# A change to a kernel

A Trainium2 kernel in raw Bass. Each change is traced through the code before it is run; then its result is given, and at the end why.

## The inputs

From the reference program:

~~~python
D_MODEL = 1024
BATCH = 1
SEQ = 256
DEPTH = 1
CHUNK = 64
Q_BLOCK = 128
MEM_LEN = 256
MEM_HEADS = 4
MEM_DIM = D_MODEL // MEM_HEADS
FOX_DIM = 64
FOX_W = D_MODEL // 4
FOX_HEADS = FOX_W // FOX_DIM
DIFF_QK_DIM = 32
DIFF_V_DIM = 2 * DIFF_QK_DIM
DIFF_W = D_MODEL // 4
DIFF_HEADS = DIFF_W // DIFF_V_DIM
HGRN_DIM = 128
HGRN_W = D_MODEL - FOX_W - DIFF_W
HGRN_HEADS = HGRN_W // HGRN_DIM
MIX_W = FOX_W + DIFF_W + HGRN_W
IN_SIZES = (FOX_W, FOX_W, FOX_W, FOX_HEADS, DIFF_W, DIFF_W, DIFF_W, HGRN_W, HGRN_W, HGRN_W, HGRN_W)
IN_W = sum(IN_SIZES)
N_EXPERTS = 16
N_GROUPS = 4
EXPERTS_PER_GROUP = N_EXPERTS // N_GROUPS
TOP_K = 2
EXPERT_FF = D_MODEL // 2
ALPHA = (2 * DEPTH) ** 0.25
BETA = (8 * DEPTH) ** -0.25
LN_EPS = 1e-5
DEPTH_2 = 2
HEAD_DIM = 64
N_SLOTS = D_MODEL // HEAD_DIM
A_HEADS = 8
A_LATENT = 128
IDX_HEADS = 8
IDX_DIM = 64
A_TOPK_MAX = 256
B_HEADS = 8
B_KV_HEADS = 2
B_WINDOW = 128
C_HEADS = 16
C_KV_HEADS = 2
CMP_BLOCK = 32
CMP_STRIDE = 16
SLC_BLOCK = 64
def setup_inputs(seed=0):
    out = dict(first_inputs(seed))
    for name, value in second_inputs(seed + 1).items():
        if name != "x":
            out[name + "_2"] = value
    return out
def setup_inputs(seed=0):
    import zlib
    import numpy as np
    out = dict(_drawn_inputs(seed))
    spreads = {}
    factors = {'lam_k2': 8.0,
     'diff_norm_g': 2.829,
     'hgrn_norm_g': 3.123,
     'ev_ckv_gain_2': 8.0,
     'ev_sinks_2': 64.0,
     'od_pe_k_2': 27.071,
     'od_pe_v_2': 4.287}
    for name, (base, spread) in spreads.items():
        noise = np.random.default_rng([zlib.crc32(name.encode()), seed]).standard_normal(out[name].shape)
        drawn = base * np.exp(spread * noise) if base else spread * noise
        out[name] = jnp.asarray(drawn.astype(out[name].dtype))
    for name, factor in factors.items():
        out[name] = (out[name] * factor).astype(out[name].dtype)
    return out
~~~

## The kernel

This version passes the check below. Parts that the changes do not touch are left out, as marked.

~~~python
import math
from contextlib import ExitStack
import numpy as np
import concourse.bass as bass
from concourse import mybir
ALU = mybir.AluOpType
ACT = mybir.ActivationFunctionType
AX = mybir.AxisListType
F32 = mybir.dt.float32
R32 = mybir.dt.float32r
P = 128
T = 256
TT = T // P
D = 1024
KT = D // P
COLS = 256
RING = 6
RAW = 4
SLOT = KT * COLS
# ... lines 20 to 65 left out
    at, off = {}, 0
    for name, a in parts:
        at[name] = (off, a.shape[1])
# ... lines 69 to 86 left out
class Layer:
    def __init__(self, name, names, group, n_exp, ff, split):
        self.name, self.names, self.group, self.split = name, names, group, split
        self.slots, self.units, self.per = SLOTS // group, n_exp // group, ff // WIDE
        self.n = self.units * self.per
        self.rounds = T // self.slots
        self.ring = RING * group
        self.every = list(range(6 * group))
# ... lines 95 to 98 left out
    def nth(self, members, r, n, i, where="in"):
        c = members.index(i) + 1
        if where != "first":
            c -= sum(m >= 4 * self.group for m in members)
        if where == "last":
            c -= sum(m < 4 * self.group for m in members)
        return r * (self.n * len(members)) + n * len(members) + c
    def slot(self, i, where="in"):
        return i - 4 * self.group if where == "last" else i % RING
    def landing(self, r, n, i, where="in"):
# ... lines 109 to 116 left out
    def adds(self, r, u, k):
# ... lines 118 to 126 left out
        self.eng, self.sem, self.n = eng, sem, 0
# ... lines 128 to 132 left out
def two_block_kernel(nc, I, out):
    ctx = ExitStack()
    with ctx:
        def sb(name, shape):
            return ctx.enter_context(nc.sbuf_tensor(name, shape, F32))[tuple(slice(None) for _ in shape)]
        def sb_rounded(name, shape):
            everything = tuple(slice(None) for _ in shape)
            with nc.sbuf_tensor(name + "_rounded", shape, F32) as same:
                rounded = same[everything]
            return sb(name, shape), rounded
        def sem(name):
            return ctx.enter_context(nc.semaphore(name))
        ring, ring_r = sb_rounded("ring", [P, RING, SLOT])
# ... lines 146 to 226 left out
        mem_tok = yT[:].rearrange("p a b -> p (a b)").rearrange("p (a b) -> p a b", a=TT)
# ... lines 228 to 295 left out
        crowded = ctx.enter_context(nc.sbuf_tensor("crowded", [P, 2], mybir.dt.int32))
        g3 = sb("g3", [P, TT, 48])
        F = [ctx.enter_context(nc.psum_tensor(f"psF{i}", [P, 512], F32)) for i in range(4)]
# ... lines 299 to 305 stand in the diff
        consts_in, params_in, table_in = sem("consts_in"), sem("params_in"), sem("table_in")
        late_params_in = sem("late_params_in")
# ... lines 308 to 334 left out
        layers = {"moe1": Layer("moe1", ("w1", "w3", "w2"), 2, E1, FF1, False),
                  "moe2": Layer("moe2", ("moe_w_gate_2", "moe_w_up_2", "moe_w_down_2"), 1, E2, FF2, True)}
# ... lines 337 to 343 stand in the diff
        chunks = []
        freed = {}
        landed = [0] * RING
        ready_at = {}
        slot_of, held_before, holder = {}, {}, [None] * RING
        splits, split_no, hi_slot, hi_before = [], {}, {}, {}
# ... lines 350 to 353 left out
        def chunk(src, kt=KT, w=COLS, split=False):
# ... lines 355 to 372 left out
        units = []
        adds = []
        turned_by_halves = []
        def unit(stage, kind, args, dest, func=ACT.Copy, scale=1.0):
# ... lines 377 to 382 left out
        def span(stage):
            n = [i for i, u in enumerate(units) if u[0] == stage]
            return n[0], n[-1] + 1
# ... lines 386 to 395 left out
        def transposes(stage, src, dst, norm=None, rest=None):
# ... lines 397 to 410 left out
        def project(stage, kind, x, src, dest, c0, n, func=ACT.Copy, scale=1.0, plain=0):
# ... lines 412 to 415 left out
        def residual(stage, src, kt=KT):
# ... lines 417 to 476 left out
        def tiles(stage, first, n=4):
# ... lines 478 to 572 left out
        def attention(stage, items):
# ... lines 574 to 584 left out
            while m < len(maps):
                two = maps[m]["v"].shape[2] == 64
# ... lines 587 to 641 left out
        attention("mix3", [([nsa_maps(j)[branch] for branch in range(2) for j in (2 * a, 2 * a + 1)], yT[:, a, :])
                           for a in range(8)])
# ... lines 644 to 659 left out
        def halves_after(no, x):
            end = next(e for e in part_end if x < e)
            got = []
            for c in splits[no:]:
                if c >= end or any(b is not None and b > x for b in (held_before[c], hi_before[c])):
                    break
                got.append(c)
            return got
# ... lines 668 to 681 left out
        G, U, Y, Z = F[0], F[1], B[0:2], [F[2], F[3], B[2], B[3]]
        def experts_loop(fori, layer, unit):
            unit(0, True, False)
            if layer.per == 1:
                for u in range(1, layer.units - 1):
                    unit(u, False, False)
            else:
# ... lines 689 to 697 stand in the diff
                        one_round(again)
                else:
                    with eng.Fori(1, layer.rounds) as again:
                        one_round(again)
# ... lines 702 to 709 stand in the diff
                    sp.wait_ge(*freed[held_before[c]])
                for row, n, at, src in pieces:
                    _, a, w = src.shape
                    sp.dma_start(ring[row:row + n, slot_of[c], at:at + a * w].rearrange("p (a n) -> p a n", a=a),
                                 src).then_inc(w_in[slot_of[c]], 16)
# ... lines 715 to 718 left out
            def load_part(w, e, c, part, slot, landed_):
                kt = KT if part < 2 else 2
# ... lines 721 to 723 left out
            def load_dense(first, steps, before, views):
                def step(c, par, g, peeled):
                    for part, w in enumerate(views):
                        if peeled:
                            sp.wait_ge(*freed[held_before[first + 3 * par + part]])
                        elif part < 2:
                            sp.wait_ge(gu_ready, g * 2 - 2)
                        else:
                            sp.wait_ge(y_ready, g * 4 - 4)
# ... lines 733 to 748 left out
            def load_round(layer, views, r):
# ... lines 750 to 764 left out
                def load(u, s, n, i, where):
# ... lines 766 to 770 left out
                    if where == "last":
                        sp.wait_ge(layer.q["used"], layer.nth(layer.every, r, layer.n - 1, slot))
                    elif not first_use:
                        d, j = layer.before({"first": 0, "second": 1}.get(where), i)
                        prev = "first" if where == "first" or where == "second" and d < 0 else "in"
                        sp.wait_ge(layer.q["used"], layer.nth(layer.every, r, n + d, j, prev))
                    elif isinstance(r, int) and r == 0:
                        sp.wait_ge(*freed[held_before[layer.first + i % RING]])
# ... lines 779 to 796 left out
                if not (isinstance(r, int) and r == 0):
                    sp.wait_ge(layer.q["used"], r * (layer.n * len(layer.every)))
                experts_loop(nc.sync.Fori, layer, unit)
                down(layer.units - 1, layer.per - 1, layer.n, "last")
            def load_routed(layer):
                views = routed_views(layer)
                load_round(layer, views, 0)
                sp.wait_ge(counted, 1 if layer.name == "moe1" else 2)
# ... lines 805 to 811 stand in the diff
            at = RAW
            for name in ("moe1", "dense", "moe2"):
# ... lines 814 to 816 left out
                if name == "dense":
                    _, steps, before = phases["dense"]
# ... lines 819 to 825 left out
            for t in range(TT):
                sp.wait_ge(ln_done, 10 + t)
                sp.dma_start(out[0, P * t:P * t + P, :], h[:, t]).then_inc(out_stored, 16)
            sp.wait_ge(out_stored, 16 * TT)
        @block.gpsimd
        def _(pool):
            pool.wait_ge(w_in[3], 16)
            for cut in (slice(0, EYE.start), slice(EYE.stop, CONST_WIDE.shape[1])):
                pool.dma_start(cw[:, cut], I["const_wide"][:, cut]).then_inc(consts_in, 16)
# ... lines 835 to 906 left out
            first, steps, _ = phases["dense"]
            def low_down(i, par):
                pool.wait_ge(dense_hi_down, i * 2 + (par + 1))
                slot, quarter = 3 * par + 2, SLOT // 4
                for a in range(4):
                    cut = slice(quarter * a, quarter * a + quarter)
# ... lines 913 to 936 left out
        def _(pe):
            mm = nc.tensor.matmul
            def weights(c):
                pe.wait_ge(w_in[slot_of[c]], ready_at[c])
                _, kt, w = chunks[c]
# ... lines 942 to 957 left out
            def split_weights(c):
                pe.wait_ge(weights_low, split_no[c] + 1)
                _, kt, w = chunks[c]
# ... lines 961 to 965 left out
            def emit(u):
                stage, kind, args, dest, _, _ = units[u]
# ... lines 968 to 974 left out
                if kind == "T" and args[1] in split_no and u in behind_norm:
                    whi, wlo = split_weights(args[1])
                    for a in input_pairs[of][1]:
                        for j in range(2):
                            cols = slice(P * j, P * j + P)
                            for k in (2 * a, 2 * a + 1):
                                pair_ready(of, k)
                                first, last_ = k == 2 * input_pairs[of][1][0], k == 2 * input_pairs[of][1][-1] + 1
                                last = product(bank[:, T * j:T * j + T], whi[:, k, cols], wlo[:, k, cols], x_hi_[:, k, :],
                                               x_lo_[:, k, :], first and j == 0, last_, True)
                elif kind == "T" and args[1] in split_no:
                    whi, wlo = split_weights(args[1])
                    for j in range(2):
                        cols = slice(P * j, P * j + P)
# ... lines 989 to 1000 left out
                elif kind == "T":
                    x, c, kt, w, _, _ = args
# ... lines 1003 to 1007 left out
                elif kind == "tok":
                    x, c, kt, w, c0, n = args
# ... lines 1010 to 1016 left out
                elif kind == "dup":
                    x, c, kt, w, c0, groups_ = args
# ... lines 1019 to 1024 left out
                elif kind == "tr":
                    src, j0, _ = args
# ... lines 1027 to 1061 left out
                elif kind == "sumsq":
                    lhs, sq, _ = args
# ... lines 1064 to 1111 left out
            def run(stage):
                for u in range(*span(stage)):
                    emit(u)
# ... lines 1115 to 1117 left out
            def turn_normed(norm):
                u0 = turned_by_halves[norm][1]
                for t in range(TT):
                    pe.wait_ge(normed_half, 3 * norm + t + 1)
                    for u in range(u0, u0 + 4):
# ... lines 1123 to 1126 left out
                        src, j0, _ = units[u][2]
# ... lines 1128 to 1132 left out
            def add(stage, early=0):
                a0, a1 = add_span(stage)
                ks = [2 * pair_ + b for pair_ in input_pairs[stage][1] for b in range(2)]
                def some(a, mine):
                    _, c, _, _ = adds[a]
# ... lines 1138 to 1264 left out
            def expert_steps(name):
                first, steps, before = phases[name]
                def gate_up(i, par, more):
                    for f in range(2):
                        n = 2 * (before + par) + f
                        pe.wait_ge(hid_ready, i * 4 + (n + 1))
                        for part in range(2):
# ... lines 1272 to 1274 left out
                            for k in range(KT):
                                cols = slice(P * f, P * f + P)
# ... lines 1277 to 1281 left out
                def down(i, par):
# ... lines 1283 to 1286 left out
                    for j in range(4):
                        t, c = j // 2, j % 2
                        pe.wait_ge(y_added, i * 8 + (4 * s + j + 1))
                        for f in range(2):
                            n, rows, cols = (2 * s + f) % 4, slice(P * t, P * t + P), slice(512 * c, 512 * c + 512)
                            last = product(B[j][:, :], hid_hi[:, n, rows], hid_lo[:, n, rows], hi[:, f, cols],
                                           lo[:, f, cols], f == 0, f == 1)
                        last.then_inc(y_ready, 1)
                per_step_pair(nc.tensor.Fori, steps, gate_up, down)
                pe.wait_ge(y_added, 4 * (before + steps) + CREDIT)
# ... lines 1297 to 1303 stand in the diff
                    return slice(layer.slots * g, layer.slots * g + layer.slots)
                def chunk(n, i, where):
                    if not layer.split:
                        place = layer.place(n, i)
                        slot = place % layer.ring
                        pe.wait_ge(q["w_in"][slot], (r * layer.n + (place // layer.ring + 1)) * 16)
                        return (raw(slot),)
                    slot = layer.slot(i, where)
                    pe.wait_ge(q["low_dve"], layer.nth(layer.every, r, n, i, where))
# ... lines 1313 to 1316 left out
                def gate_up(n, part, j, where):
                    bank, ws = (G, U)[part], weights_of(n, 2 * part + j, where, 4)
                    for k in range(4):
                        kk, first_, last_ = 4 * j + k, j == 0 and k == 0, j == 1 and k == 3
                        for g in range(group):
# ... lines 1322 to 1324 left out
                            else:
                                ins = mm(bank[rows(g), :], xgT[:, kk, rows(g)], ws[g][0][:, k, :], start=first_, stop=last_)
                            if k == 3:
                                ins.then_inc(q["used"], 1)
                def down(u, s, n, where, next_rows=None):
                    pe.wait_ge(q["turned_dve" if layer.split else "turned_act"], steps_done + n)
                    if s == 0:
                        past(q["y_dve"], 2 * units_done + 2 * u)
                    for j in range(2):
# ... lines 1334 to 1342 stand in the diff
                                        ins = product(Y[c][:, :], hiddenT_hi[:, ff, :], hiddenT_lo[:, ff, :],
                                                      ws[g][0][:, f, cols], ws[g][1][:, f, cols], first_, last_)
                                    else:
                                        ins = mm(Y[c][rows(g), :], hiddenT[:, ff, rows(g)], ws[g][0][:, f, cols],
# ... lines 1347 to 1352 stand in the diff
                        ins = nc.tensor.transpose(Z[0][:, P * f:P * f + P], hidden_tok[:, P * f:P * f + P], eye)
                    ins.then_inc(q["turned"], 1)
                def gather(u, spare):
                    buf = u % 3 if per == 1 else 0
                    pe.wait_ge(q["picked"], units_done + u + 1)
                    if spare is not None:
                        pe.wait_ge(q["added"], spare)
                    halves_h = (h_hi, h_lo_of[layer.name])
                    for a in range(2):
                        cols = slice(512 * a, 512 * a + 512)
# ... lines 1363 to 1367 left out
                def turn_rows(u):
                    rows_ = xg_rows1 if per == 1 else xg_rows2
                    for a in range(2):
                        pe.wait_ge(q["rows_saved"], (units_done + u) * 2 + 2)
                        for k in range(4):
                            kk = 4 * a + k
                            cols = slice(kk, None, KT) if per == 1 else slice(P * kk, P * kk + P)
                            ins = nc.tensor.transpose(Z[2 + a][:, P * k:P * k + P], rows_[:, cols], eye)
                        ins.then_inc(q["slots_ready"], 1)
                def marks(u):
                    buf = u % 3 if per == 1 else 0
                    pe.wait_ge(q["gates"], units_done + u + 1)
                    for t in range(TT):
                        nc.tensor.transpose(Z[1][:, P * t:P * t + P], pick_r[:, buf, t, :], eye)
                    for g in range(group):
                        for t in range(TT):
                            ins = mm(Z[1][rows(g), 2 * P:2 * P + 1], pick_r[:, buf, t, rows(g)],
                                     gate_cols[:, buf, t, g:g + 1], start=(t == 0), stop=(t == TT - 1))
# ... lines 1386 to 1394 stand in the diff
                        mm(bank[:, :], pickT[:, t, :].bitcast(R32), halves_y[layer.name][1][:, c, :].bitcast(R32), start=False, stop=True)\
                            .then_inc(q["scattered"], 1)
# ... lines 1397 to 1399 left out
                def step(u, s, begin, end):
                    n, begins = u * per + s, begin and s == 0
                    where = "first" if begins else "in"
                    if s == 0:
                        xs = 2 if layer.split else 1
                        pe.wait_ge(q["slots_act"], (units_done + u) * xs + xs)
                        pe.wait_ge(q["slots_dve"], (units_done + u) * xs + xs)
# ... lines 1407 to 1410 left out
                    scattered = per == 1 and (isinstance(u, int) and u >= 2) or per > 1 and s == 1 and not begin
                    if not begins:
                        if s == 2:
                            pe.wait_ge(q["added"], layer.adds(r, u, 0))
                        elif per == 1 and (u >= 2 or not (isinstance(r, int) and r == 0)):
                            pe.wait_ge(q["added"], layer.adds(r, u - 2, 0))
# ... lines 1417 to 1423 left out
                    if per == 1 and not begin or per > 1 and s == 1:
                        mine = u if per > 1 else u - 1
                        if scattered:
                            pe.wait_ge(q["added"], layer.adds(r, out_of, 1))
                        marks(mine)
                    if s == per - 1 and not end:
                        gather(u + 1, layer.adds(r, out_of, 3) if scattered else None)
# ... lines 1431 to 1433 left out
                    elif next_rows is not None:
                        turn_rows(next_rows)
                def gate_up_wait(n):
                    past(q["hidden"], steps_done + n)
# ... lines 1438 to 1443 stand in the diff
                turn(layer.n)
                if per == 1:
                    pe.wait_ge(q["turned_act"], steps_done + layer.n)
                    scatter(units_ - 2)
                    pe.wait_ge(q["added"], layer.adds(r, units_ - 2, 1))
                    marks(units_ - 1)
                down(units_ - 1, per - 1, layer.n, "last")
                if per == 1:
                    pe.wait_ge(q["added"], layer.adds(r, units_ - 1, 0))
# ... lines 1453 to 1464 stand in the diff
            pe.wait_ge(table_in, 32)
            pe.wait_ge(set_up, 1)
            run("bias rows")
            pe.wait_ge(params_in, 16 * N_PARAMS)
            run("parameters turned")
# ... lines 1470 to 1487 left out
            pe.wait_ge(proj_saved, saved("mem1 queries"))
# ... lines 1489 to 1576 left out
        def _(act):
# ... lines 1578 to 1586 left out
                request()
                answer(ap_(std, veps, ACT.Sqrt))
            def half_root(t):
# ... lines 1590 to 1597 stand in the diff
                        act.wait_ge(*freed[hi_before[c]])
# ... lines 1599 to 1606 stand in the diff
            def feed_last(stage):
                weight_highs(adds[add_span(stage)[1] - 1][1])
            def save_one(u):
                save_unit(u)
                if chunk_done(u) is not None:
                    weight_highs(chunk_done(u))
            def save(stage, later=0):
                u0, u1 = span(stage)
                for u in range(u0, u1 - later):
# ... lines 1616 to 1627 left out
            def save_unit(u):
                    _, kind, args, dest, func, scale = units[u]
# ... lines 1630 to 1747 left out
            def token_highs(layer):
                ap_(h_hi.bitcast(R32), h[:], ACT.Copy).then_inc(layer.q["tokens_act"], 1)
            def routed_round(layer, r, later=None):
                q, per, units_ = layer.q, layer.per, layer.units
                steps_done, units_done = r * layer.n, r * units_
# ... lines 1753 to 1755 left out
                def high(n, i, where="in"):
                    slot = layer.slot(i, where)
                    act.wait_ge(q["w_in"][slot], layer.landing(r, n, i, where) * 16)
                    ap_(w_hi[slot].bitcast(R32), ring[:, slot], ACT.Copy).then_inc(q["high"], 1)
                def silu(n, where):
                    act.wait_ge(q["used"], layer.nth(layer.every, r, n, 2 * layer.group - 1, where))
                    past(q["hidden"], steps_done + n)
                    ap_(hidden_sg, G[:, :], ACT.Silu).then_inc(q["silu"], 1)
                def turned(n):
                    act.wait_ge(q["turned"], steps_done + n)
                    src = Z[0][:, :].rearrange("p (f s) -> p f s", f=4)
                    ap_(hiddenT_hi.bitcast(R32) if layer.split else hiddenT, src, ACT.Copy).then_inc(q["turned_act"], 1)
                def rows(u):
                    rows_ = xg_rows1 if per == 1 else xg_rows2
                    for a in range(2):
                        act.wait_ge(q["gathered"], (units_done + u) * 2 + (a + 1))
                        ap_(rows_[:, 512 * a:512 * a + 512], Z[2 + a][:, :], ACT.Copy).then_inc(q["rows_saved"], 1)
                def slots(u):
                    for a in range(2 if layer.split else 1):
                        act.wait_ge(q["slots_ready"], (units_done + u) * 2 + (a + 1))
                        src, cut = Z[2 + a][:, :].rearrange("p (k s) -> p k s", k=4), slice(4 * a, 4 * a + 4)
                        ap_(xgT_hi[:, cut].bitcast(R32) if layer.split else xgT[:, cut], src, ACT.Copy)\
# ... lines 1778 to 1785 stand in the diff
                        step(u, s, begin and s == 0, end and s == per - 1, end)
                def step(u, s, begins, ends, end):
# ... lines 1788 to 1791 left out
                    silu(n, where)
                    if not begins:
                        turned(n)
# ... lines 1795 to 1814 left out
                if later is not None:
                    later()
# ... lines 1817 to 1820 left out
                turned(layer.n)
                y_high(units_ - 1, layer.n, "last")
# ... lines 1823 to 1829 stand in the diff
            root()
            save("mem1 values")
            save("bias rows")
            save("parameters turned")
            act.wait_ge(proj_saved, saved("parameters turned"))
            act.wait_ge(params_in, 16 * N_PARAMS)
            save("ln0 transposed")
            forget = span("mix1")[0] + 3
            for u in range(*span("mix1")):
# ... lines 1839 to 1875 left out
            for u in squares:
                ap_(units[u][3], units[u][3], ACT.Exp, scale=-0.5).then_inc(proj_saved, 1)
# ... lines 1878 to 1890 left out
            first_sum(layers["moe1"], ALPHA1)
            token_highs(layers["moe1"])
            save("compressed bias")
            save("count1")
            routed_layer(layers["moe1"])
            save("mem2 transposed")
            first_highs("mem2 keys and values")
            root()
# ... lines 1899 to 1905 stand in the diff
                if i == 0:
                    first, end = span("mix2")
                    save_unit(first)
                    weight_highs(last_chunk("mem2 keys and values"))
                    for u in range(first, end):
                        if u > first:
                            save_unit(u)
                        if chunk_done(u) is not None:
                            weight_highs(chunk_done(u))
# ... lines 1915 to 1981 left out
        def _(dve):
# ... lines 1983 to 1994 left out
            def sums(src, j):
                for t in range(TT):
# ... lines 1997 to 2012 stand in the diff
                        weight_lows(chunk_done(u))
            def last_low(stage):
                weight_lows(adds[add_span(stage)[1] - 1][1])
            def input_pair(stage, i, x, halves_):
                first, order = input_pairs[stage]
                cut = slice(2 * order[i], 2 * order[i] + 2)
                hi_, lo_ = halves_
                V.tensor_copy(hi_[:, cut].bitcast(R32), x[:, cut]).then_inc(inputs_high, 1)
                dve.wait_ge(inputs_high, first + i + 1)
                V.tensor_tensor(lo_[:, cut].bitcast(R32), x[:, cut], hi_[:, cut], ALU.subtract).then_inc(inputs_low, 1)
            def inputs_turned(stage, transposed, x, halves_):
                for i in range(len(input_pairs[stage][1])):
                    dve.wait_ge(proj_saved, span(transposed)[0] + i + 1)
                    input_pair(stage, i, x, halves_)
            def inputs_attended(stage, i, group):
                dve.wait_ge(o_saved, group + 1)
# ... lines 2029 to 2043 left out
            def scale_normed(src, t, cut):
                V.tensor_scalar(h[:, t, cut], src[:, t, cut], mvar[:, t, 0:1], rstd[:, t:t + 1],
                                ALU.subtract, ALU.mult).then_inc(normed_half, 1)
# ... lines 2047 to 2087 left out
            def add(stage, alpha, behind=None):
                a0, a1 = add_span(stage)
                for a in range(a0, a1 - 1):
                    _, c, _, j = adds[a]
                    hs = h[:, :, COLS * j:COLS * j + COLS]
                    dve.wait_ge(res_ready, a + 1)
                    V.scalar_tensor_tensor(out=hs, in0=hs, scalar=alpha, in1=pair(F[a % 4]), op0=ALU.mult,
                                           op1=ALU.add).then_inc(res_added, 1)
                    dve.wait_ge(res_added, a + 1)
# ... lines 2097 to 2102 stand in the diff
                for t in range(TT):
                    if t == 0:
                        dve.wait_ge(res_half, halves_added[0])
                    else:
                        dve.wait_ge(res_ready, a1)
                    ins = V.scalar_tensor_tensor(out=h[:, t, cols], in0=h[:, t, cols], scalar=alpha,
                                                 in1=F[(a1 - 1 + t) % 4][:, 0:COLS], op0=ALU.mult, op1=ALU.add)
                    if t == 0:
                        do(ins)
                    else:
                        ins.then_inc(res_added, 1)
# ... lines 2114 to 2120 stand in the diff
                for m in bundle:
                    mp, (buf, n) = maps[m], s_of(m)
# ... lines 2123 to 2282 left out
            def dense_tokens():
                for a in range(4):
                    cut = slice(2 * a, 2 * a + 2)
                    dve.wait_ge(proj_saved, span("ln5 transposed")[0] + a + 1)
                    V.tensor_copy(x_hi[:, cut].bitcast(R32), hT[:, cut]).then_inc(tokens_hi, 1)
# ... lines 2288 to 2291 left out
            def expert_steps(name):
                first, steps, before = phases[name]
                def hidden(i, par, more):
                    for f in range(2):
# ... lines 2296 to 2300 left out
                        V.tensor_copy(hid_hi[:, n % 4].bitcast(R32), hid_all[:, n % 2]).then_inc(hid_parted, 1)
# ... lines 2302 to 2306 left out
                def gather(i, par, half=None):
                    s = before + par
                    for j in range(4) if half is None else (2 * half, 2 * half + 1):
# ... lines 2310 to 2314 left out
                                               op1=ALU.add).then_inc(y_added, 1)
                def gather_or_end(i, par):
# ... lines 2317 to 2323 stand in the diff
                        done = i * 8 + (4 * s + 2 * t + c + 1)
                        dve.wait_ge(y_added, done + CREDIT)
# ... lines 2326 to 2330 left out
                    do(sums_of(t))
                    norm_half(t)
# ... lines 2333 to 2339 stand in the diff
                    if not (isinstance(value, int) and value <= 0):
                        dve.wait_ge(semaphore, value)
# ... lines 2342 to 2344 left out
                def low(n, i, where="in"):
                    slot = layer.slot(i, where)
                    dve.wait_ge(q["high"], layer.nth(layer.every, r, n, i, where))
                    V.tensor_tensor(ring_r[:, slot].bitcast(R32), ring[:, slot], w_hi[slot], ALU.subtract)\
                        .then_inc(q["low_dve"], 1)
                def turned(n):
                    dve.wait_ge(q["turned_act"], steps_done + n)
                    V.tensor_tensor(hiddenT_lo.bitcast(R32), Z[0][:, :].rearrange("p (f s) -> p f s", f=4), hiddenT_hi,
                                    ALU.subtract).then_inc(q["turned_dve"], 1)
                def slots(u):
                    if layer.split:
                        for a in range(2):
                            cut = slice(4 * a, 4 * a + 4)
                            dve.wait_ge(q["slots_act"], (units_done + u) * 2 + (a + 1))
                            V.tensor_tensor(xgT_lo[:, cut].bitcast(R32), Z[2 + a][:, :].rearrange("p (k s) -> p k s", k=4),
                                            xgT_hi[:, cut], ALU.subtract).then_inc(q["slots_dve"], 1)
                    else:
                        dve.wait_ge(q["slots_ready"], (units_done + u) * 2 + 2)
                        V.tensor_copy(xgT[:, 4:8], Z[3][:, :].rearrange("p (k s) -> p k s", k=4)).then_inc(q["slots_dve"], 1)
                def hidden(n, where):
                    dve.wait_ge(q["silu"], steps_done + n + 1)
                    dve.wait_ge(q["used"], layer.nth(layer.every, r, n, 4 * group - 1, where))
                    V.tensor_tensor(hidden_tok, hidden_sg, U[:, :], ALU.mult).then_inc(q["hidden"], 1)
                def save_marks(u):
                    dve.wait_ge(q["marked"], units_done + u + 1)
                    V.tensor_copy(pickT.bitcast(R32), Z[1][:, 0:2 * P].rearrange("p (t s) -> p t s", t=TT))
                    V.tensor_copy(gate_slot, Z[1][:, 2 * P:2 * P + 1]).then_inc(q["marks_saved"], 1)
# ... lines 2372 to 2376 left out
                def scattered(u):
# ... lines 2378 to 2416 left out
                if not (isinstance(r, int) and r == 0):
                    V.tensor_scalar(route_slot, route_slot, -1.0 * layer.slots, None, ALU.add).then_inc(q["shifted"], 1)
                    dve.wait_ge(q["shifted"], r)
# ... lines 2420 to 2425 left out
                    low(0, 1, "first")
                slots(0)
# ... lines 2428 to 2433 stand in the diff
                    low(layer.n, 5, "last")
                    turned(layer.n)
                if per == 1:
                    scattered(units_ - 2)
                    save_marks(units_ - 1)
                y_low(units_ - 1)
# ... lines 2440 to 2447 stand in the diff
            first_lows("mem1 keys")
            lows_through("mem1 keys")
            def params():
                lows_through("mem1 values")
# ... lines 2452 to 2458 left out
            dve.wait_ge(x_in, 16)
# ... lines 2460 to 2486 left out
            def level_argument(lv):
                b = LEVELS[lv]
                cut = lambda x: x.rearrange("p h t -> p (h t)").rearrange("p (n a b) -> p n a b", a=2, b=b)
# ... lines 2490 to 2650 left out
        self.tensor, self.at = tensor, at
# ... lines 2652 to 2655 left out
def kernel(**inputs):
# ... lines 2657 to 2662 left out
    for name, a in named.items():
        a = np.ascontiguousarray(a)
        arrays[f"in_{name}_dram"] = a
        args[name] = nc.dram_tensor(f"in_{name}_dram", a.shape, mybir.dt.from_np(a.dtype), kind="ExternalInput").ap()
# ... lines 2667 to 2670 left out
~~~

## The check

Each version is built for the chip and then run in the instruction-level simulator with its race detector on. The run must end, and the outputs must be finite and agree with the reference within bounds. A version can fail by a data race, a semaphore race, a deadlock, NaN or inf, wrong values, a read of memory that it has not written, or a refusal by the build. The simulator fills memory that was never written with NaN and refuses most reads of bytes that still belong to an earlier tile.

## Change 1, to the kernel above

~~~diff
--- before.py
+++ after.py
@@ -299,7 +299,8 @@
         B = [ctx.enter_context(nc.psum_tensor(f"psB{i}", [P, 512], F32)) for i in range(4)]
         def pair(bank, w=T):
             return bank[:, 0:2 * w].rearrange("p (a b) -> p a b", a=2)
-        x_in, mem_in, mem2_in = sem("x_in"), sem("mem_in"), sem("mem2_in")
+        x_in, mem2_in = sem("x_in"), sem("mem2_in")
+        mem_half_in = [sem(f"mem_half_in{a}") for a in range(2)]
         eye_in = sem("identity_in")
         weights_high, weights_low = sem("weights_high"), sem("weights_low")
         inputs_high, inputs_low = sem("inputs_high"), sem("inputs_low")
@@ -337,7 +338,7 @@
         for name, layer in layers.items():
             layer.q = {k: sem(f"{name}_{k}") for k in (
                 "tokens_act", "tokens_dve", "picked", "gates", "gathered", "rows_saved", "slots_ready", "slots_act", "slots_dve", "high", "low_dve", "used",
-                "silu", "hidden", "turned", "turned_act", "turned_dve", "marked", "marks_saved", "y_act", "y_dve", "scattered", "shifted",
+                "silu", "hidden", "turned", "turned_act", "turned_dve", "marked", "marks_saved", "y_half", "y_act", "y_dve", "scattered", "shifted",
                 "added")}
             layer.q["w_in"] = [sem(f"{name}_weights_in{i}") for i in range(layer.ring)]
         chosen_ready, counted = sem("experts_chosen"), sem("experts_counted")
@@ -689,9 +690,10 @@
                 with fori(1, layer.units - 1) as u:
                     unit(u, False, False)
             unit(layer.units - 1, False, True)
-        def crowded_rounds(eng, layer, one_round):
+        def crowded_flag(eng, layer):
             at = list(layers).index(layer.name)
-            full = eng.value_load(crowded[P - 1:P, at:at + 1], min_val=0, max_val=1)
+            return eng.value_load(crowded[P - 1:P, at:at + 1], min_val=0, max_val=1)
+        def crowded_rounds(eng, layer, full, one_round):
             with eng.If(full > 0):
                 if layer.rounds == 2 or eng is nc.sync:
                     for again in range(1, layer.rounds):
@@ -702,8 +704,10 @@
         block = ctx.enter_context(nc.Block())
         @block.sync
         def _(sp):
-            sp.dma_start(mem_tok, I["mem"][0].rearrange("(t p) d -> p t d", p=P)).then_inc(mem_in, 16)
             sp.dma_start(eye, I["const_wide"][:, EYE]).then_inc(eye_in, 16)
+            for a in range(2):
+                cols = slice(D // 2 * a, D // 2 * a + D // 2)
+                sp.dma_start(mem_tok[:, :, cols], I["mem"][0].rearrange("(t p) d -> p t d", p=P)[:, :, cols]).then_inc(mem_half_in[a], 16)
             def load(c):
                 pieces, kt, w = chunks[c]
                 if held_before[c] is not None:
@@ -805,7 +809,7 @@
                 def again(r):
                     load_round(layer, views, r)
                     sp.wait_ge(layer.q["added"], layer.adds(r, layer.units, 0))
-                crowded_rounds(nc.sync, layer, again)
+                crowded_rounds(nc.sync, layer, crowded_flag(nc.sync, layer), again)
             for c in range(RAW):
                 load(c)
             sp.dma_start(h[:], I["x"][0].rearrange("(t p) d -> p t d", p=P)).then_inc(x_in, 16)
@@ -1297,7 +1301,7 @@
             def past(semaphore, value):
                 if not (isinstance(value, int) and value <= 0):
                     pe.wait_ge(semaphore, value)
-            def routed_round(layer, r):
+            def routed_round(layer, r, later=None):
                 q, per, units_, group = layer.q, layer.per, layer.units, layer.group
                 steps_done, units_done = r * layer.n, r * units_
                 def rows(g):
@@ -1334,9 +1338,9 @@
                         if j == 1 and next_rows is not None:
                             turn_rows(next_rows)
                         ws = weights_of(n, 4 + j, where, 2)
-                        for f in range(2):
-                            ff, first_, last_ = 2 * j + f, s == 0 and j == 0 and f == 0, s == per - 1 and j == 1 and f == 1
-                            for c in range(2):
+                        for c in range(2):
+                            for f in range(2):
+                                ff, first_, last_ = 2 * j + f, s == 0 and j == 0 and f == 0, s == per - 1 and j == 1 and f == 1
                                 cols = slice(512 * c, 512 * c + 512)
                                 for g in range(group):
                                     if layer.split:
@@ -1347,6 +1351,8 @@
                                                  start=first_, stop=last_)
                                     if f == 1 and c == 1:
                                         ins.then_inc(q["used"], 1)
+                                if last_ and c == 0:
+                                    ins.then_inc(q["y_half"], 1)
                 def turn(n):
                     pe.wait_ge(q["hidden"], steps_done + n)
                     for f in range(4):
@@ -1386,9 +1392,10 @@
                     ins.then_inc(q["marked"], 1)
                 def scatter(u, turned_n=None):
                     pe.wait_ge(q["marks_saved"], units_done + u + 1)
-                    pe.wait_ge(q["y_dve"], 2 * units_done + 2 * u + 2)
                     for k, (t, c) in enumerate(((0, 0), (0, 1), (1, 0), (1, 1))):
                         bank = Z[(1 + k) % 4]
+                        if k < 2:
+                            pe.wait_ge(q["y_dve"], 2 * units_done + 2 * u + 1 + k)
                         if k == 3 and turned_n is not None:
                             pe.wait_ge(q["turned_dve" if layer.split else "turned_act"], turned_n)
                         mm(bank[:, :], pickT[:, t, :].bitcast(R32), halves_y[layer.name][0][:, c, :].bitcast(R32), start=True, stop=False)
@@ -1438,6 +1445,8 @@
                 pe.wait_ge(q["tokens_dve"], 1)
                 gather(0, None)
                 turn_rows(0)
+                if later is not None:
+                    later()
                 experts_loop(nc.tensor.Fori, layer, unit)
                 if per == 1:
                     pe.wait_ge(q["added"], layer.adds(r, units_ - 2, 0))
@@ -1453,12 +1462,16 @@
                 scatter(units_ - 1)
                 pe.wait_ge(q["added"], layer.adds(r, units_, 0))
             def routed_layer(layer):
-                routed_round(layer, 0)
-                pe.wait_ge(counted, 1 if layer.name == "moe1" else 2)
-                crowded_rounds(nc.tensor, layer, lambda r: routed_round(layer, r))
+                full = []
+                def read_flag():
+                    pe.wait_ge(counted, 1 if layer.name == "moe1" else 2)
+                    full.append(crowded_flag(nc.tensor, layer))
+                routed_round(layer, 0, read_flag)
+                crowded_rounds(nc.tensor, layer, full[0], lambda r: routed_round(layer, r))
             pe.wait_ge(eye_in, 16)
-            pe.wait_ge(mem_in, 16)
-            run("mem1 transposed")
+            for u in range(*span("mem1 transposed")):
+                pe.wait_ge(mem_half_in[(u - span("mem1 transposed")[0]) // 2], 16)
+                emit(u)
             pe.wait_ge(proj_saved, saved("mem1 transposed"))
             run("mem1 keys")
             run("mem1 values")
@@ -1590,8 +1603,8 @@
                 request()
                 answer(ap_(std[:, t:t + 1], veps[:, t:t + 1], ACT.Sqrt))
             highs = [0]
-            def weight_highs(x):
-                for c in halves_after(highs[0], x):
+            def weight_highs(x, most=None):
+                for c in halves_after(highs[0], x)[:most]:
                     _, kt, w = chunks[c]
                     act.wait_ge(w_in[slot_of[c]], ready_at[c])
                     if hi_before[c] is not None:
@@ -1599,8 +1612,8 @@
                     ap_(ring_r[:, hi_slot[c], 0:kt * w].bitcast(R32), ring[:, slot_of[c], 0:kt * w], ACT.Copy)\
                         .then_inc(weights_high, 1)
                     highs[0] += 1
-            def first_highs(stage):
-                weight_highs(units[span(stage)[0]][2][1] - 1)
+            def first_highs(stage, most=None):
+                weight_highs(units[span(stage)[0]][2][1] - 1, most)
             def feed(stage):
                 for a in range(add_span(stage)[0], add_span(stage)[1] - 1):
                     weight_highs(adds[a][1])
@@ -1778,8 +1791,11 @@
                             .then_inc(q["slots_act"], 1)
                 def y_high(u, n, where):
                     act.wait_ge(q["marks_saved"], units_done + u + 1)
-                    act.wait_ge(q["used"], layer.nth(layer.every, r, n, 6 * layer.group - 1, where))
                     for c in range(2):
+                        if c == 0:
+                            act.wait_ge(q["y_half"], units_done + u + 1)
+                        else:
+                            act.wait_ge(q["used"], layer.nth(layer.every, r, n, 6 * layer.group - 1, where))
                         ap_(halves_y[layer.name][0][:, c].bitcast(R32), Y[c][:, :], ACT.Identity, scale=gate_slot[:, 0:1]).then_inc(q["y_act"], 1)
                 def unit(u, begin, end):
                     for s in range(per):
@@ -1823,7 +1839,7 @@
             def routed_layer(layer, later=None):
                 routed_round(layer, 0, later)
                 act.wait_ge(counted, 1 if layer.name == "moe1" else 2)
-                crowded_rounds(nc.scalar, layer, lambda r: routed_round(layer, r))
+                crowded_rounds(nc.scalar, layer, crowded_flag(nc.scalar, layer), lambda r: routed_round(layer, r))
             save("mem1 transposed")
             first_highs("mem1 keys")
             save("mem1 keys")
@@ -1899,7 +1915,7 @@
             save("mem2 keys and values", later=2)
             for i in range(2):
                 if i == 1:
-                    first_highs("mix3")
+                    first_highs("mix3", 1)
                     half_root(0)
                     half_root(1)
                 save(f"ln{3 * i + 3} transposed")
@@ -1997,16 +2013,16 @@
                     ins = V.bn_stats(stats[:, t, j, :], src[:, t, COLS * j:COLS * j + COLS])
                 return ins
             lows = [0]
-            def weight_lows(x):
-                for c in halves_after(lows[0], x):
+            def weight_lows(x, most=None):
+                for c in halves_after(lows[0], x)[:most]:
                     _, kt, w = chunks[c]
                     dve.wait_ge(weights_high, split_no[c] + 1)
                     raw = ring[:, slot_of[c], 0:kt * w]
                     V.tensor_tensor(ring_r[:, slot_of[c], 0:kt * w].bitcast(R32), raw, ring_r[:, hi_slot[c], 0:kt * w],
                                     ALU.subtract).then_inc(weights_low, 1)
                     lows[0] += 1
-            def first_lows(stage):
-                weight_lows(units[span(stage)[0]][2][1] - 1)
+            def first_lows(stage, most=None):
+                weight_lows(units[span(stage)[0]][2][1] - 1, most)
             def lows_through(stage, later=0):
                 for u in range(span(stage)[0], span(stage)[1] - later):
                     if chunk_done(u) is not None:
@@ -2097,6 +2113,18 @@
                     sums(h, j)
                     if a + 2 < a1:
                         weight_lows(c)
+                two = []
+                for next_ in halves_after(lows[0], adds[a1 - 2][1]):
+                    _, kt, w = chunks[next_]
+                    for cut in (slice(0, kt * w // 2), slice(kt * w // 2, kt * w)):
+                        two.append((next_, cut))
+                def low_piece(next_, cut):
+                    dve.wait_ge(weights_high, split_no[next_] + 1)
+                    return V.tensor_tensor(ring_r[:, slot_of[next_], cut].bitcast(R32), ring[:, slot_of[next_], cut],
+                                           ring_r[:, hi_slot[next_], cut], ALU.subtract)
+                assert len(two) in (0, 2)
+                if two:
+                    low_piece(*two[0])
                 _, _, _, j = adds[a1 - 1]
                 cols = slice(COLS * j, COLS * j + COLS)
                 halves_added[0] += 1
@@ -2114,7 +2142,9 @@
                         dve.wait_ge(res_added, a1)
                     do(V.bn_stats(stats[:, t, j, :], h[:, t, cols]))
                     norm_half(t)
-                weight_lows(adds[a1 - 2][1])
+                if two:
+                    low_piece(*two[1]).then_inc(weights_low, 1)
+                    lows[0] += 1
                 if behind is not None:
                     behind()
             def score_bundle(bundle):
@@ -2317,7 +2347,7 @@
                     if not (isinstance(i, int) and i == (steps - 1) // 2):
                         gather(i, par)
                 per_step_pair(nc.vector.Fori, steps, hidden, gather_or_end)
-                first_lows("mix3")
+                first_lows("mix3", 1)
                 s, i = before, (steps - 1) // 2
                 def sums_of(t):
                     for c in range(2):
@@ -2333,7 +2363,7 @@
             def token_lows(layer):
                 dve.wait_ge(layer.q["tokens_act"], 1)
                 V.tensor_tensor(h_lo_of[layer.name].bitcast(R32), h[:], h_hi, ALU.subtract).then_inc(layer.q["tokens_dve"], 1)
-            def routed_round(layer, r):
+            def routed_round(layer, r, later=None):
                 q, per, units_, group = layer.q, layer.per, layer.units, layer.group
                 steps_done, units_done = r * layer.n, r * units_
                 def past(semaphore, value):
@@ -2428,6 +2458,8 @@
                 if layer.split:
                     low(0, 2, "first")
                     low(0, 3, "first")
+                if later is not None:
+                    later()
                 experts_loop(V.Fori, layer, unit)
                 if layer.split:
                     low(layer.n, 4, "last")
@@ -2440,8 +2472,9 @@
                 scattered(units_ - 1)
                 dve.wait_ge(q["added"], layer.adds(r, units_, 0))
             def routed_layer(layer):
-                routed_round(layer, 0)
-                crowded_rounds(V, layer, lambda r: routed_round(layer, r))
+                full = []
+                routed_round(layer, 0, lambda: full.append(crowded_flag(V, layer)))
+                crowded_rounds(V, layer, full[0], lambda r: routed_round(layer, r))
             V.memset(ones[:], 1.0).then_inc(hid_ready, CREDIT)
             V.memset(eps, EPS).then_inc(y_added, CREDIT)
             inputs_turned("mem1 keys", "mem1 transposed", memT, halves_mem)
~~~

### Trace

1. The hunks in the diff's order:
 - `mem_in` becomes `mem_half_in[0..1]`. Each moe layer gains a `y_half` semaphore.
 - `crowded_rounds` is split; `crowded_flag` loads `crowded[127, at]`.
 - sync: `eye` goes first, then `mem_tok` in two column halves of 512.
 - sync's routed call passes the flag in.
 - PE `routed_round` gains `later`. `down` swaps its f and c loops and increments `y_half`. `scatter` waits on `y_dve` per half. PE reads its flag before `experts_loop`. "mem1 transposed" waits per half.
 - ACT: `weight_highs` and `first_highs` take `most`; `y_high` waits `y_half` for c=0; `first_highs("mix3", 1)`.
 - DVE: the same `most`; `add` cuts one low part into two pieces; `first_lows("mix3", 1)`; the flag is read before `experts_loop`.

2. Memory halves. Does a transpose read columns still in flight? D=1024, so half 0 is columns 0..511. `inputs_turned` and `dense_tokens` count one transposing unit per two k blocks, hence four units per stage. `(u - first) // 2` gives 0,0,1,1: units 0 and 1 read k=0..3 (columns 0..511), units 2 and 3 read k=4..7. Each DMA has its own semaphore and PE waits for the full 16, which is what the Trainium skill on DMA requires for landed data. `pe.wait_ge(eye_in, 16)` stays in front. Any other reader of the old `mem_in` name would stand in left-out lines; none is printed.

3. `down` after the swap. For one j the order is (c0,f0),(c0,f1),(c1,f0),(c1,f1). `first_` needs s=0, j=0, f=0, so each of Y[0] and Y[1] starts once. For moe1, group=2 writes disjoint row groups, and `rows(0)` and `rows(1)` follow in the same order within a bank as before. Does a second start clear a live sum? With 64 slots per group the rows are 0..63 and 64..127, different quadrants, and the Trainium skill's PSUM page clears per bank and quadrant. For moe2, group=1, so the question does not arise.

4. The counts. `used` fires at `f == 1 and c == 1`, still the last read of that weight slot for each g, so its total per j is unchanged. `y_half` fires when `last_ and c == 0`: s=per-1, j=1, f=1, after the g loop, so once per unit. That instruction has c=0 and never carries the `used` increment too. Unit 0 brings 1 and unit u brings u+1, matching `units_done + u + 1`; later rounds add `units_`.

5. `y_high` c=0 now runs while PE writes c=1. Do they share a bank? `Y = B[0:2]`, so ACT reads B[0] and PE writes B[1]; no collision. Is Y[0] finished? The incrementing matmul is its last writer, and matmuls complete in program order. Next overwrite: the next `down` at s=0 waits `past(q["y_dve"], 2 * units_done + 2 * u)`, which counts both halves of the earlier unit.

6. WAR on `halves_y[..][0][:, 0]`: could ACT overwrite it while the previous scatter reads it? At the printed tail PE issues `scatter(units_ - 2)`, waits `added`, then `marks(units_ - 1)`, then `down(units_ - 1)`. `y_high` waits `marks_saved` for its own unit and then `y_half` from that `down`, both behind the earlier scatter. The printed part of `step` puts the `added` wait of `out_of` in front of `marks(mine)` too. The c=1 wait on `used` still precedes every later ACT instruction, so any weight overwrite relying on it keeps it. Closed.

7. `scatter`. k=0 uses c=0 and waits 2u+1; k=1 uses c=1 and waits 2u+2; k=2,3 reuse them. `y_low` is left out; the old wait of 2u+2 fits two increments per unit, in c order as ACT's `y_act` is given. Bank for k=0 is Z[1], whose reader is `save_marks`, covered by `marks_saved`. Z[2] is first written after the full 2u+2, as before. DVE reading Y[1] meanwhile is in B[1], not Z[1]=F[3].

8. PE's early flag. Could `counted` come only after PE's expert loop? Its increment is left out. In the printed lines DVE has no wait on `counted`, while sync, PE and ACT do, which points to DVE as the writer. DVE itself now loads the flag before its own loop. If the count belongs to routing in front of the picks, PE's wait is satisfied early; nothing printed makes it depend on expert results.

9. DVE's flag: can its sequencer load before its own datapath wrote `crowded`? The Trainium skill says DRAIN does not make a same-engine read-after-write safe, so a wait is needed. Before `later()` DVE runs `slots(0)`, which waits `slots_act` or `slots_ready`. Those follow PE's `turn_rows(0)`, ACT's `rows`, PE's `gather(0, None)` and its `picked` wait. A `crowded` write queued before pick 0 is complete by then, VectorE's queue being strict FIFO. The write's place is not printed, so this is the thinnest link. The loaded value is used only in the later `If`, and `full[0]` is filled in round 0 only.

10. `most=1` for mix3. Can a chunk lose its halves? `[:most]` shortens the list and `highs[0]`/`lows[0]` advance per chunk done, so later calls resume at the next. After the first chunk's last unit, `weight_highs(chunk_done(u))` in `save_one` yields the second; `lows_through` does likewise. PE needs chunk two only after the units of chunk one, whose saving depends on chunk one alone. The mix3 call sites are left out; no cycle appears in the printed helpers.

11. The split low in `add`. With four adds, the loop calls `weight_lows(c)` for a0 and a0+1; the remaining call was for `adds[a1 - 2]`. `two` uses that x, so it yields the same chunk list. With one newly freed high slot that is one chunk, two pieces; at a part's end it is none. The assert would stop the build on two chunks, but one x step frees one slot.

12. Deadlock in `add`? The first piece waits `weights_high` before the norm halves, earlier than before. ACT's `feed` covers a up to a1-2 inclusive and leaves only the last to `feed_last`, so that high is in `feed`; where `feed` stands against `half_root` is left out, though the separate `feed_last` suggests it precedes. The high itself needs only the weights and the release of the chunk at a1-2, already multiplied when `res_ready` reached a1-1.

13. Do the pieces publish correctly? Cuts 0..kt*w/2 and kt*w/2..kt*w are disjoint, in place and elementwise. Only the second increments `weights_low`; VectorE is strict FIFO, so the first piece precedes it. `lows[0] += 1` once matches one increment. No later call reads `lows[0]` in between in the printed lines.

14. Weighing. Counts, banks and reuse orders close. The riskiest new access is DVE's early load of `crowded`, closed by `slots(0)`'s wait behind `picked` provided the write precedes the picks; next is the early wait on `weights_high` in `add`. Neither shows a fault in the printed lines, so the forecast is a pass.

Verdict before the run: it passes the check (chance of passing: 82 in 100).

### Result

The version passed the check.

## Why change 1 passed

A near version failed with a semaphore race:

~~~text
SemaphoreRace: PE (I-2186) waits for semaphore $101 mem_in >= 16, which can be met by SP (I-53) (incremented it to 16) and also by SP (I-54) (incremented it to 32): on hardware the wait may pass after either.
~~~

From that version to this one:

~~~diff
--- before.py
+++ after.py
@@ -300,5 +300,6 @@
         def pair(bank, w=T):
             return bank[:, 0:2 * w].rearrange("p (a b) -> p a b", a=2)
-        x_in, mem_in, mem2_in = sem("x_in"), sem("mem_in"), sem("mem2_in")
+        x_in, mem2_in = sem("x_in"), sem("mem2_in")
+        mem_half_in = [sem(f"mem_half_in{a}") for a in range(2)]
         eye_in = sem("identity_in")
         weights_high, weights_low = sem("weights_high"), sem("weights_low")
@@ -707,5 +708,5 @@
             for a in range(2):
                 cols = slice(D // 2 * a, D // 2 * a + D // 2)
-                sp.dma_start(mem_tok[:, :, cols], I["mem"][0].rearrange("(t p) d -> p t d", p=P)[:, :, cols]).then_inc(mem_in, 16)
+                sp.dma_start(mem_tok[:, :, cols], I["mem"][0].rearrange("(t p) d -> p t d", p=P)[:, :, cols]).then_inc(mem_half_in[a], 16)
             def load(c):
                 pieces, kt, w = chunks[c]
@@ -1470,5 +1471,5 @@
             pe.wait_ge(eye_in, 16)
             for u in range(*span("mem1 transposed")):
-                pe.wait_ge(mem_in, 16 if u < span("mem1 transposed")[0] + 2 else 32)
+                pe.wait_ge(mem_half_in[(u - span("mem1 transposed")[0]) // 2], 16)
                 emit(u)
             pe.wait_ge(proj_saved, saved("mem1 transposed"))
~~~

The riskiest place is the split load of `mem_tok`. Two DMAs now fill it, and PE begins transposing when only the first half has landed. Each half has its own counter: `mem_half_in = [sem(f"mem_half_in{a}") for a in range(2)]`, and the wait is `pe.wait_ge(mem_half_in[(u - span("mem1 transposed")[0]) // 2], 16)`. Only one DMA can bring each counter to 16.

The near version sent both DMAs to `mem_in` and waited for 16 before the first two units and 32 after. Its message says that the wait of PE (I-2186) for `mem_in >= 16` can be met by SP (I-53) and also by SP (I-54). Per the message, the wait may pass after either DMA.

The Trainium skill on DMA gives the reason: up to 16 engines each add their own increment, completion is not FIFO per issuing engine, and two DMAs in flight on one semaphore can fill each other's count. So 16 on a shared counter need not mean that columns 0..511 are present. The deciding rule, from that page and the message, is therefore one semaphore per DMA in flight where a wait counts only some of the DMAs and the others are ordered neither after that wait nor after the counted increments.

The other edits passed in the same run; `y_half` rises once per unit, after the last matmul into `Y[0]`.

On a chip. No chip run of this version is shown, and a pass in the simulator leaves that open.

The trace in hindsight. The forecast was right. Step 2 decided it: "Each DMA has its own semaphore and PE waits for the full 16"; the near version's message bears that out. It took four transposing units with two k blocks each from how `inputs_turned` and `dense_tokens` count them, since the unit list is left out.

Step 14 ranked DVE's load of `crowded` riskiest, whereas the near version failed at the memory halves that step 2 had closed.

Steps 8 and 9 rested on the unprinted writer of `crowded` and `counted`; steps 7, 10 and 12 on the left-out `y_low`, mix3 call sites and order of `feed` against `half_root`. The pass settles the assert on `two` and, in the simulator only, the doubts about the early flag reads and the wait on `weights_high` in `add`.

To carry over. When one load is split into several DMAs whose consumer starts after the first, check that each piece has its own semaphore, or that the pieces a wait does not count are ordered after that wait or after the counted ones, since without that order partial counts on a shared one do not say which piece landed.
